# A change to a kernel

A Trainium2 kernel in raw Bass. Each change is traced through the code before it is run; then its result is given, and at the end why.

## The inputs

From the reference program:

~~~python
D_MODEL = 1024
BATCH = 1
SEQ = 512
DEPTH = 2
N_A = DEPTH // 2
N_B = DEPTH - N_A
RET_HEADS = 4
RET_DK = D_MODEL // RET_HEADS
RET_DV = 2 * RET_DK
RET_CHUNK = 128
RET_ROT_BASE = 10000.0
NSA_HEADS = 16
NSA_GROUPS = 4
NSA_HD = D_MODEL // NSA_HEADS
NSA_REP = NSA_HEADS // NSA_GROUPS
L_CMP = 32
CMP_STRIDE = 16
L_SLC = 64
N_SELECT = 16
WINDOW = 512
CMP_HIDDEN = 4 * NSA_HD
Q_BLOCK = 128
ROPE_THETA = 500000.0
ROPE_DIMS = NSA_HD // 4
D_FF = -(-(8 * D_MODEL) // (3 * 256)) * 256
EPS = 1e-6
NEG = -1e30
BIG = 1e9
kernel_name = 'yoco_retnet_nsa_hybrid'
_drawn_inputs = setup_inputs
def setup_inputs(seed: int = 0) -> dict:
    key = jax.random.key(seed)
    ks = jax.random.split(key, 20)
    f32 = jnp.float32
    ret_in = 2 * RET_HEADS * RET_DK + 2 * RET_HEADS * RET_DV
    nsa_in = NSA_HEADS * NSA_HD + 3 * NSA_HEADS
    def w(k, shape, fan_in):
        return jax.random.normal(k, shape, f32) * (fan_in ** -0.5)
    def gain(k, shape):
        return 1.0 + 0.05 * jax.random.normal(k, shape, f32)
    return {
        'x': jax.random.normal(ks[0], (BATCH, SEQ, D_MODEL), f32),
        'norms': gain(ks[1], (DEPTH, 4, D_MODEL)),
        'ret_w_in': w(ks[2], (N_A, D_MODEL, ret_in), D_MODEL),
        'ret_gn': gain(ks[3], (N_A, RET_HEADS * RET_DV)),
        'ret_w_out': w(ks[4], (N_A, RET_HEADS * RET_DV, D_MODEL), RET_HEADS * RET_DV),
        'nsa_w_in': w(ks[5], (N_B, D_MODEL, nsa_in), D_MODEL),
        'nsa_w_out': w(ks[6], (N_B, NSA_HEADS * NSA_HD, D_MODEL), NSA_HEADS * NSA_HD),
        'kv_norm': gain(ks[7], (D_MODEL,)),
        'w_kv': w(ks[8], (D_MODEL, 6 * NSA_GROUPS * NSA_HD), D_MODEL),
        'cmp_pos_k': 0.1 * jax.random.normal(ks[9], (L_CMP, NSA_HD), f32),
        'cmp_pos_v': 0.1 * jax.random.normal(ks[10], (L_CMP, NSA_HD), f32),
        'cmp_w1_k': w(ks[11], (L_CMP * NSA_HD, CMP_HIDDEN), L_CMP * NSA_HD),
        'cmp_w2_k': w(ks[12], (CMP_HIDDEN, NSA_HD), CMP_HIDDEN),
        'cmp_w1_v': w(ks[13], (L_CMP * NSA_HD, CMP_HIDDEN), L_CMP * NSA_HD),
        'cmp_w2_v': w(ks[14], (CMP_HIDDEN, NSA_HD), CMP_HIDDEN),
        'ffn_w_in': w(ks[15], (DEPTH, D_MODEL, 2 * D_FF), D_MODEL),
        'ffn_w_out': w(ks[16], (DEPTH, D_FF, D_MODEL), D_FF),
    }
def setup_inputs(seed=0):
    import zlib
    import numpy as np
    out = dict(_drawn_inputs(seed))
    spreads = {}
    factors = {'cmp_pos_k': 4.803}
    for name, (base, spread) in spreads.items():
        noise = np.random.default_rng([zlib.crc32(name.encode()), seed]).standard_normal(out[name].shape)
        drawn = base * np.exp(spread * noise) if base else spread * noise
        out[name] = __import__('jax').numpy.asarray(drawn.astype(out[name].dtype))
    for name, factor in factors.items():
        out[name] = (out[name] * factor).astype(out[name].dtype)
    return out
~~~

## The kernel

This version passes the check below. Parts that the changes do not touch are left out, as marked.

~~~python
from contextlib import ExitStack
import numpy as np
import concourse.bass as bass
from concourse import mybir
F32 = mybir.dt.float32
F32R = mybir.dt.float32r
BF16 = mybir.dt.bfloat16
ALU = mybir.AluOpType
ACT = mybir.ActivationFunctionType
AX = mybir.AxisListType
P = 128
D = 1024
T = 512
TT = T // P
KD = D // P
W = 512
RH, DK, DV = 4, 256, 512
NH, NG, REP, HD = 16, 4, 4, 64
FF = 2816
FJ = FF // 256
KF = FF // P
NCMP = 31
CB = 32
LP = 16
ROT = 8
EPS = 1e-6
NEG = -1e30
RAW = 8
RING = 4
U_RET = 0
U_RO = U_RET + RH * 3 * KD
U_FI = [U_RO + 2 * 16, 0]
U_FO = [U_FI[0] + FJ * KD, 0]
U_KV = U_FO[0] + 2 * KF
U_Q0 = U_KV + 3 * KD
U_CMP = U_Q0 + KD
U_Q1 = U_CMP + LP
U_NO = U_Q1 + KD
U_FI[1] = U_NO + 2 * KD
U_FO[1] = U_FI[1] + FJ * KD
U_END = U_FO[1] + 2 * KF
SET_A, SET_B = 0, 4
# ... lines 43 to 72 left out
def lay_out_columns(norms, kv_norm, ret_gn, cmp_pos_k, cmp_pos_v):
    rows = [norms[0, 0], norms[0, 2], norms[1, 0], norms[1, 2], kv_norm, ret_gn[0]]
    cols = [r.reshape(-1, P).T for r in rows]
    cols += [p.reshape(LP, P).T for p in (cmp_pos_k, cmp_pos_v)]
    return np.ascontiguousarray(np.concatenate(cols, axis=1))
def yoco_kernel(nc, x, norms, ret_w_in, ret_w_out, nsa_w_in, nsa_w_out, w_kv,
                cmp_w1_k, cmp_w2_k, cmp_w1_v, cmp_w2_v, ffn_w_in, ffn_w_out, feature_columns,
                c_ret, c_decay, c_causal, c_small, out):
    with ExitStack() as ctx:
        def sb(name, shape, dt=F32, stack=ctx):
            return stack.enter_context(nc.sbuf_tensor(name, shape, dt))
        def sem(name):
            return ctx.enter_context(nc.semaphore(name))
# ... lines 86 to 89 left out
        work = sb("work", [P, 8, W])
# ... lines 91 to 100 left out
        base = sb("base", [P, 4, TT])
# ... lines 102 to 126 left out
            mv = sb("mv", [P, TT, 2], F32, s)
            gvar = sb("gvar", [P, 3, TT], F32, s)
        with ExitStack() as s:
            yT = sb("yT", [P, 2, 16, T], F32R, s)
        with ExitStack() as s:
            hT_f = sb("hT_f", [P, 2, KD, T], F32R, s)
            aT = sb("aT", [P, 2, KF, T], F32R, s)
        with ExitStack() as s:
            kvT = sb("kvT", [P, 2, KD, T], F32R, s)
# ... lines 136 to 156 left out
            blank = s.enter_context(nc.sbuf_tensor("over_cT", [P, 8 * T], F32))
# ... lines 158 to 167 left out
            oT = sb("oT", [P, 2, KD, T], F32R, s)
# ... lines 169 to 177 left out
        o_acc = normed_v
        ps = ctx.enter_context(nc.psum_tensor("ps", [P, 8, W], F32))
        names = """consts_in tables_in gain_in nsa_in w_hi w_lo w_used
            norm_sq norm_std norm_rstd normed hT_psum hT_hi hT_lo
            tile_out post_sq post_base post_std post_rstd post_gain x_ready masks casts
            rot_prod rot_sum qk_hi qk_lo v_hi v_lo s_full s_dec s_hi s_lo
            g_silu o_full o_bn o_mv o_var o_std o_rstd o_cent y_done yT_psum yT_hi yT_lo
            ff_silu ff_a ff_hi ff_lo
            kv_v kv_k rope_prod rope_done kd_hi kd_lo gw_hi gw_lo gate_full gate_done
            tp_full tp_act tp_dve shifted b_hi b_lo q_copied qs_hi qs_lo
            gate_sig gate_T_full hid_done hid_T_full hid_k_done rep_zero rep_done ckz_zero ckz_done cT_full cT_act cT_dve ck_full ck_hi ck_lo cv_full cv_done
            cs_full cs_masked cs_max cs_sub cs_exp cs_sum cs_inv cs_some cs_coef cs_tp cs_pT cs_pv o_cmp
            sc_full max_done exp_done pt_full pt_act pt_dve pv_done l_inv a_coef a_scaled a_pair o_added
            oT_psum oT_hi oT_lo stored""".split()
        S = {n: sem(n) for n in names}
# ... lines 193 to 195 left out
        T_LAG, V_LAG = 3, 5
        def by_act(n):
            return n % 3 == 0
        def copies(n, act_copies):
            return sum(by_act(m) == act_copies for m in range(n + 1))
        def plus(c, it, per):
            return c if it is None else c + it * per
        @block.sync
        def _(sp):
            def load(u, src, it=None, per=0, cols=1):
                if u >= RAW or it is not None:
                    sp.wait_ge(S["w_lo"], plus(u - RAW + 1, it, per))
                dst = raw[:, u % RAW, :]
                if cols > 1:
                    dst = dst.rearrange("p (c n) -> p c n", c=cols)
                sp.dma_start(dst, src).then_inc(raw_in[u % RAW], 16)
            ret = ret_w_in[0].rearrange("(k p) n -> p k n", p=P)
            ret_qk = ret[:, :, 0:2 * RH * DK].rearrange("p k (c n) -> p k c n", c=2)
            def head_loads(h, it):
                for k in range(KD):
                    load(k, ret_qk[:, k, :, bass.ds(h * DK, DK)], it, 24, cols=2)
                for part in range(2):
                    col = 2 * RH * DK + part * RH * DV
                    for k in range(KD):
                        load(KD * (part + 1) + k, ret[:, k, bass.ds(h * DV + col, DV)], it, 24)
# ... lines 221 to 225 left out
            def out_loads(u0, w, tiles):
                v = w.rearrange("(k p) n -> p k n", p=P)
                for half in range(2):
                    for k in range(tiles):
                        load(u0 + half * tiles + k, v[:, k, half * W:(half + 1) * W])
            out_loads(U_RO, ret_w_out[0], 16)
            def ffn_loads(layer):
                v = ffn_w_in[layer].rearrange("(k p) (c n) -> p k c n", p=P, c=2)
                u0 = U_FI[layer]
                with sp.Fori(0, FJ) as b:
                    for k in range(KD):
                        load(u0 + k, v[:, k, :, bass.ds(b * 256, 256)], b, KD, cols=2)
                out_loads(U_FO[layer], ffn_w_out[layer], KF)
# ... lines 239 to 260 left out
            def gain_load(i):
                layer, n = i // 2, 1 + 2 * (i % 2)
                pool.dma_start(gain_row[:], norms[layer, n:n + 1, :].broadcast_to([P, D])).then_inc(S["gain_in"], 16)
            gain_load(0)
            pool.wait_ge(S["consts_in"], 32)
            nc.gpsimd.tensor_copy(ident_b[:], ident).then_inc(S["y_done"], 1)
# ... lines 267 to 304 left out
                nc.gpsimd.tensor_tensor(o, o, otmp[:, 0, :], ALU.add).then_inc(S["o_added"], 1)
# ... lines 306 to 308 left out
        def _(act):
            A = nc.scalar.activation
            def hi(u, it=None, per=0):
                act.wait_ge(raw_in[u % RAW], plus(16 * (u // RAW + 1), it, 16 * (per // RAW)))
                if u >= RING:
                    act.wait_ge(S["w_used"], plus(u - 3, it, per))
                A(whi[:, u % RING, :], raw[:, u % RAW, :], ACT.Copy).then_inc(S["w_hi"], 1)
            def x_squares(j, t):
                A(normed_v[:, t, :], xs[:, t, :], ACT.Square, scale=D ** -0.5, accum_out=means[:, j, t:t + 1]
                  ).then_inc(S["norm_sq"], 1)
                act.wait_ge(S["norm_sq"], 4 * j + t + 1)
                A(std[:, j, t:t + 1], means[:, j, t:t + 1], ACT.Sqrt, bias=eps[:, 0:1]).then_inc(S["norm_std"], 1)
            def hT_hi(j, dests):
                if j == 0:
                    act.wait_ge(S["consts_in"], 32)
                for k in range(KD):
                    act.wait_ge(S["hT_psum"], 8 * j + k + 1)
                    for dst, gain in dests:
                        ins = A(dst[:, 0, k, :], ps[:, SET_B + k % 4, :], ACT.Copy,
                                scale=gains[:, gain, k:k + 1])
                    ins.then_inc(S["hT_hi"], 1)
            def half_square(i, half, t):
                A(normed_v[:, t, half * W:(half + 1) * W], ps[:, (SET_B, SET_A)[half] + t, :], ACT.Square,
                  scale=D ** -0.5, accum_out=halves[:, i, half, t:t + 1]).then_inc(S["post_sq"], 1)
            def out_phase(i, u0, tiles, before=None):
# ... lines 334 to 342 left out
                for t in range(TT + 1):
                    if t < TT:
                        if t < TT - 1:
                            act.wait_ge(S["tile_out"], 3 * i + t + 1)
                        else:
                            act.wait_ge(S["w_used"], u0 + 2 * tiles)
                        half_square(i, 1, t)
                        act.wait_ge(S["post_sq"], 8 * i + 5 + t)
# ... lines 351 to 370 left out
            with act.Fori(0, 2) as it:
                for p in range(2):
                    u0 = 24 * p
                    xb, yb = (SET_A, SET_B) if p == 0 else (SET_B, SET_A)
                    def n4(c):
                        return it * 8 + (4 * p + c)
                    for n in range(4, 12):
                        hi(u0 + n, it, 48)
                    for m in range(4):
                        act.wait_ge(S["rot_sum"], n4(m + 1))
                        A(qk_r[:, 0, m // 2, m % 2, :], work[:, 4 * (m // 2) + 2 * (m % 2), :], ACT.Copy
                          ).then_inc(S["qk_hi"], 1)
                    for n in range(12, 20):
                        hi(u0 + n, it, 48)
                    act.wait_ge(S["w_used"], it * 48 + (u0 + 16))
                    for t in range(TT):
                        A(v_r[:, 0, t, :], ps[:, yb + t, :], ACT.Copy).then_inc(S["v_hi"], 1)
                    at_col = 0
                    for j in range(TT):
                        w = T - j * P
                        act.wait_ge(S["s_dec"], n4(j + 1))
                        A(dec_r[:, 0, at_col:at_col + w], work[:, j, 0:w], ACT.Copy).then_inc(S["s_hi"], 1)
                        at_col += w
                    for n in range(20, 28):
                        hi(u0 + n, it, 48)
                    act.wait_ge(S["w_used"], it * 48 + (u0 + 24))
                    act.wait_ge(S["y_done"], n4(1))
                    for t in range(TT):
                        A(gate_r[:, t, :], ps[:, yb + t, :], ACT.Silu).then_inc(S["g_silu"], 1)
                    act.wait_ge(S["o_var"], it * 2 + (p + 1))
                    A(gvar[:, 1, :], gvar[:, 0, :], ACT.Sqrt).then_inc(S["o_std"], 1)
            def yT_hi(k):
                act.wait_ge(S["yT_psum"], k + 1)
                A(yT[:, 0, k, :], ps[:, SET_A + k % 4, :], ACT.Copy, scale=ret_gain[:, k:k + 1]
                  ).then_inc(S["yT_hi"], 1)
            for k in range(4):
                yT_hi(k)
            out_phase(0, U_RO, 16, yT_hi)
            def ffn(layer):
                hT_hi(1 + 2 * layer, [(hT_f, 1 + 2 * layer)])
                f0 = FJ * layer
                u0 = U_FI[layer]
                def job(b, par, first=False, it=None):
                    bank = SET_A if par % 2 == 0 else SET_B
                    q = par % 2
                    for n in range(4, 12):
                        hi(u0 + 8 * b + n, it, 16)
                    act.wait_ge(S["w_used"], plus(u0 + 8 * b + 8, it, 16))
                    if not first:
                        act.wait_ge(S["ff_a"], plus(2 * (f0 + b - 1), it, 4))
                    for f in range(2):
                        A(work[:, 2 * q + f, :], ps[:, bank + f, :], ACT.Silu).then_inc(S["ff_silu"], 1)
                    for f in range(2):
                        act.wait_ge(S["ff_a"], plus(2 * (f0 + b) + f + 1, it, 4))
                        if it is None:
                            dst = aT[:, 0, 2 * b + f, :]
                        else:
                            dst = aT[:, 0, bass.ds(it * 4 + (2 * b + f), 1), :]
                        A(dst, work[:, 4 + 2 * q + f, :] if it is None else work[:, 4 + 2 * q + f:5 + 2 * q + f, :],
                          ACT.Copy).then_inc(S["ff_hi"], 1)
                job(0, 0, True)
                job(1, 1, True)
                with act.Fori(0, 4) as it:
                    job(2, 0, it=it)
                    job(3, 1, it=it)
                job(10, 0)
                nc.scalar.preload_act_table(ACT.Sqrt)
                out_phase(1 + 2 * layer, U_FO[layer], KF)
            ffn(0)
            hT_hi(2, [(kvT, 4), (hT_n, 2)])
            def v_copies(c):
                bank = (SET_A, SET_B, SET_A)[c]
                act.wait_ge(S["w_used"], U_KV + KD * (c + 1))
                for t in range(TT):
                    dst = v_tok0[:, t, 256:512] if c == 0 else v_all[:, c - 1, t, :]
                    A(dst, ps[:, bank + t, 256:512], ACT.Copy).then_inc(S["kv_v"], 1)
            def tp_dst(m):
                if m < 8:
                    return cT[0:HD, m, :], HD
                if m < 24:
                    c, g, part = (m - 8) // 8, (m - 8) % 8 // 2, m % 2
                    return kT2[:, c, g, part, :], P
                return qT2[:, m - 24, :], P
            def tp_items(lo_m, hi_m):
                for m in range(lo_m, hi_m):
                    if m % 2 == 1:
                        dst, n = tp_dst(m)
                        act.wait_ge(S["tp_full"], m + 1)
                        A(dst, ps[0:n, (SET_A if m < 8 else SET_B) + m % 4, :], ACT.Copy).then_inc(S["tp_act"], 1)
            for n in range(4, 12):
                hi(U_KV + n)
            v_copies(0)
            for n in range(12, 16):
                hi(U_KV + n)
            for n in range(16, 20):
                hi(U_KV + n)
            v_copies(1)
            tp_items(0, 8)
            act.wait_ge(S["nsa_in"], 16 * 4)
            A(gwhi[:], gw[:], ACT.Copy).then_inc(S["gw_hi"], 1)
            for n in range(20, 28):
                hi(U_KV + n)
            v_copies(2)
            act.wait_ge(S["shifted"], 16)
            for n in range(8):
                hi(U_Q0 + 4 + n)
                for m in range(4 * n, 4 * n + 4):
                    kv_i, lp = divmod(m, LP)
                    A(bT[:, 0, kv_i, lp, :].rearrange("p (g n) -> p g n", g=NG),
                      cT[:, kv_i * 4:kv_i * 4 + 4, 2 * lp:2 * lp + 481:16], ACT.Identity,
                      bias=pos_sb[:, kv_i, lp:lp + 1]).then_inc(S["b_hi"], 1)
            def q_copies(j, bank):
                act.wait_ge(S["w_used"], (U_Q0, U_Q1)[j] + KD)
                for t in range(TT):
                    A(q_tok[:, j, t, :], ps[:, bank + t, :], ACT.Copy, scale=HD ** -0.5).then_inc(S["q_copied"], 1)
            def qs_hi(j):
                act.wait_ge(S["rope_done"], 2 * (4 + j))
                for t in range(TT):
                    A(qs[:, t, :, 0, :], q_tok[:, j, t, :].rearrange("p (h d) -> p h d", h=8), ACT.Copy
                      ).then_inc(S["qs_hi"], 1)
# ... lines 491 to 496 left out
            for n in range(16):
                hi(U_CMP + 4 + n)
                if n < 8:
                    c, t = divmod(n, TT)
                    act.wait_ge(S["rope_done"], 2 * (c + 2))
                    A(kd[:, c, t, :, 0, :].rearrange("p g (u d) -> p g u d", u=2),
                      k_tok[:, c, t, :].rearrange("p (g d) -> p g d", g=NG).unsqueeze(2)
                      .broadcast_to([P, NG, 2, HD]), ACT.Copy).then_inc(S["kd_hi"], 1)
                if n == 8:
                    qs_hi(0)
# ... lines 507 to 532 left out
            def p_copy(n):
                w = (n // 32 + 1) * P
                act.wait_ge(S["pt_full"], n + 1)
                if n >= 4:
                    act.wait_ge(S["pv_done"], n - 3)
                A(probT[:, n % 4, 0:w], ps[:, 4 + n % 2, 0:w], ACT.Copy).then_inc(S["pt_act"], 1)
# ... lines 539 to 550 left out
            def oT_hi(k):
                act.wait_ge(S["oT_psum"], k + 1)
                A(oT[:, 0, k, :], ps[:, SET_A + k % 4, :], ACT.Copy).then_inc(S["oT_hi"], 1)
# ... lines 554 to 559 left out
        def _(dve):
            V = nc.vector
            def lo(u, it=None, per=0):
                dve.wait_ge(S["w_hi"], plus(u + 1, it, per))
                V.tensor_tensor(wlo[:, u % RING, :], raw[:, u % RAW, :], whi[:, u % RING, :].bitcast(F32),
                                ALU.subtract).then_inc(S["w_lo"], 1)
            def normalise(j, t):
                dve.wait_ge(S["norm_std"], 4 * j + t + 1)
                V.reciprocal(rstd[:, j, t:t + 1], std[:, j, t:t + 1]).then_inc(S["norm_rstd"], 1)
                dve.wait_ge(S["norm_rstd"], 4 * j + t + 1)
                V.tensor_scalar(normed_v[:, t, :], xs[:, t, :], rstd[:, j, t:t + 1], None, ALU.mult
                                ).then_inc(S["normed"], 1)
            def hT_lo(j, dests):
                for k in range(KD):
                    dve.wait_ge(S["hT_hi"], 8 * j + k + 1)
                    for dst, gain in dests:
                        ins = V.scalar_tensor_tensor(
                            out=dst[:, 1, k, :], in0=ps[:, SET_B + k % 4, :], scalar=gains[:, gain, k:k + 1],
                            in1=dst[:, 0, k, :].bitcast(F32), op0=ALU.mult, op1=ALU.subtract)
                    ins.then_inc(S["hT_lo"], 1)
            def gained(i, half, t):
                V.tensor_tensor(normed_v[:, t, half * W:(half + 1) * W], ps[:, (SET_B, SET_A)[half] + t, :],
                                gain_row[:, half * W:(half + 1) * W], ALU.mult).then_inc(S["post_gain"], 1)
# ... lines 583 to 617 left out
            dve.wait_ge(S["tables_in"], 48)
            V.tensor_copy(causal_b[:], causal).then_inc(S["o_cent"], 1)
            with dve.Fori(0, 2) as it:
                for p in range(2):
                    u0 = 24 * p
                    xb, yb = (SET_A, SET_B) if p == 0 else (SET_B, SET_A)
                    def n4(c):
                        return it * 8 + (4 * p + c)
                    def n1(c=1):
                        return it * 2 + (p + c)
                    for n in range(4, 12):
                        lo(u0 + n, it, 48)
                    dve.wait_ge(S["w_used"], it * 48 + (u0 + 8))
                    dve.wait_ge(S["y_done"], n4(1))
                    for m in range(2):
                        a, b = ps[:, xb + 2 * m, :], ps[:, xb + 2 * m + 1, :]
                        for n, (src, f) in enumerate(((a, 0), (b, 1), (a, 1), (b, 0))):
                            V.tensor_tensor(work[:, 4 * m + n, :], src, rot_tab[:, f, :], ALU.mult
                                            ).then_inc(S["rot_prod"], 1)
                        dve.wait_ge(S["rot_prod"], it * 16 + (8 * p + 4 * m + 4))
                        V.tensor_tensor(work[:, 4 * m, :], work[:, 4 * m, :], work[:, 4 * m + 1, :], ALU.subtract
                                        ).then_inc(S["rot_sum"], 1)
                        V.tensor_tensor(work[:, 4 * m + 2, :], work[:, 4 * m + 2, :], work[:, 4 * m + 3, :],
                                        ALU.add).then_inc(S["rot_sum"], 1)
                    for m in range(4):
                        dve.wait_ge(S["qk_hi"], n4(m + 1))
                        V.tensor_tensor(qk_r[:, 1, m // 2, m % 2, :], work[:, 4 * (m // 2) + 2 * (m % 2), :],
                                        qk_r[:, 0, m // 2, m % 2, :].bitcast(F32), ALU.subtract
                                        ).then_inc(S["qk_lo"], 1)
                    for n in range(12, 20):
                        lo(u0 + n, it, 48)
                    for t in range(TT):
                        dve.wait_ge(S["v_hi"], n4(t + 1))
                        V.tensor_tensor(v_r[:, 1, t, :], ps[:, yb + t, :], v_r[:, 0, t, :].bitcast(F32),
                                        ALU.subtract).then_inc(S["v_lo"], 1)
                    dve.wait_ge(S["s_full"], n1())
# ... lines 654 to 659 left out
                    for j in range(TT):
                        w = T - j * P
                        dve.wait_ge(S["s_hi"], n4(j + 1))
                        V.tensor_tensor(dec_r[:, 1, at_col:at_col + w], work[:, j, 0:w],
                                        dec_r[:, 0, at_col:at_col + w].bitcast(F32), ALU.subtract
                                        ).then_inc(S["s_lo"], 1)
                        at_col += w
                    for n in range(20, 28):
                        lo(u0 + n, it, 48)
                    dve.wait_ge(S["o_full"], n1())
                    for t in range(TT):
                        V.bn_stats(bn[:, t, :], ps[:, xb + t, :]).then_inc(S["o_bn"], 1)
                    for t in range(TT):
                        dve.wait_ge(S["o_bn"], n4(t + 1))
                        dve.nop(nofuse=True)
                        V.bn_aggr(mv[:, t, :], bn[:, t, :]).then_inc(S["o_mv"], 1)
                    dve.wait_ge(S["o_mv"], n4(TT))
                    V.tensor_scalar(gvar[:, 0, :], mv[:, :, 1], EPS, None, ALU.add).then_inc(S["o_var"], 1)
                    dve.wait_ge(S["o_std"], n1())
                    V.reciprocal(gvar[:, 2, :], gvar[:, 1, :]).then_inc(S["o_rstd"], 1)
                    dve.wait_ge(S["o_rstd"], n1())
                    for t in range(TT):
                        V.tensor_scalar(work[:, 4 + t, :], ps[:, xb + t, :], mv[:, t, 0:1], gvar[:, 2, t:t + 1],
                                        ALU.subtract, ALU.mult).then_inc(S["o_cent"], 1)
            def yT_lo(k):
                dve.wait_ge(S["yT_hi"], k + 1)
                V.scalar_tensor_tensor(out=yT[:, 1, k, :], in0=ps[:, SET_A + k % 4, :],
                                       scalar=ret_gain[:, k:k + 1], in1=yT[:, 0, k, :].bitcast(F32),
                                       op0=ALU.mult, op1=ALU.subtract).then_inc(S["yT_lo"], 1)
            for k in range(4):
                yT_lo(k)
            out_phase(0, U_RO, 16, yT_lo)
            def ffn(layer):
                u0 = U_FI[layer]
                hT_lo(1 + 2 * layer, [(hT_f, 1 + 2 * layer)])
                f0 = FJ * layer
                def job(b, par, it=None):
                    bank = SET_A if par % 2 == 0 else SET_B
                    q = par % 2
                    for n in range(4, 12):
                        lo(u0 + 8 * b + n, it, 16)
                    for f in range(2):
                        dve.wait_ge(S["ff_silu"], plus(2 * (f0 + b) + f + 1, it, 4))
                        V.tensor_tensor(work[:, 4 + 2 * q + f, :], ps[:, bank + 2 + f, :], work[:, 2 * q + f, :],
                                        ALU.mult).then_inc(S["ff_a"], 1)
                    for f in range(2):
                        dve.wait_ge(S["ff_hi"], plus(2 * (f0 + b) + f + 1, it, 4))
                        if it is None:
                            a_hi, a_lo, src = aT[:, 0, 2 * b + f, :], aT[:, 1, 2 * b + f, :], work[:, 4 + 2 * q + f, :]
                        else:
                            k = bass.ds(it * 4 + (2 * b + f), 1)
                            a_hi, a_lo, src = aT[:, 0, k, :], aT[:, 1, k, :], work[:, 4 + 2 * q + f:5 + 2 * q + f, :]
                        V.tensor_tensor(a_lo, src, a_hi.bitcast(F32), ALU.subtract).then_inc(S["ff_lo"], 1)
                job(0, 0)
                job(1, 1)
                with dve.Fori(0, 4) as it:
                    job(2, 0, it)
                    job(3, 1, it)
                job(10, 0)
                out_phase(1 + 2 * layer, U_FO[layer], KF)
            ffn(0)
            hT_lo(2, [(kvT, 4), (hT_n, 2)])
            def rope(buf, heads, r):
                v = buf.rearrange("p t (h d) -> p t h d", d=HD)
                a, b = v[:, :, :, 0:ROT], v[:, :, :, ROT:2 * ROT]
                cos = rope_tab[:, 0].unsqueeze(2).broadcast_to([P, TT, heads, ROT])
                sin = rope_tab[:, 1].unsqueeze(2).broadcast_to([P, TT, heads, ROT])
                t = [rope_t[:, n, 0:TT * heads * ROT].rearrange("p (t h e) -> p t h e", t=TT, h=heads)
                     for n in range(4)]
                for n, (src, f) in enumerate(((a, cos), (b, sin), (a, sin), (b, cos))):
                    V.tensor_tensor(t[n], src, f, ALU.mult).then_inc(S["rope_prod"], 1)
                dve.wait_ge(S["rope_prod"], 4 * (r + 1))
                V.tensor_tensor(a, t[0], t[1], ALU.subtract).then_inc(S["rope_done"], 1)
                V.tensor_tensor(b, t[2], t[3], ALU.add).then_inc(S["rope_done"], 1)
            def kv_job(c):
                bank = (SET_A, SET_B, SET_A)[c]
                dst = v_tok0[:, :, 0:256] if c == 0 else k_tok[:, c - 1]
                for t in range(TT):
                    dve.wait_ge(S["kv_v"], 4 * c + t + 1)
                    V.tensor_copy(dst[:, t, :], ps[:, bank + t, 0:256]).then_inc(S["kv_k"], 1)
                dve.wait_ge(S["kv_k"], 4 * (c + 1))
                rope(dst, NG, c)
            def tp_items(lo_m, hi_m):
                for m in range(lo_m, hi_m):
                    if m % 2 == 0:
                        if m < 8:
                            dst, n = cT[0:HD, m, :], HD
                        elif m < 24:
                            dst, n = kT2[:, (m - 8) // 8, (m - 8) % 8 // 2, 0, :], P
                        else:
                            dst, n = qT2[:, m - 24, :], P
                        dve.wait_ge(S["tp_full"], m + 1)
                        V.tensor_copy(dst, ps[0:n, (SET_A if m < 8 else SET_B) + m % 4, :]).then_inc(S["tp_dve"], 1)
            for n in range(4, 12):
                lo(U_KV + n)
            kv_job(0)
            for n in range(12, 20):
                lo(U_KV + n)
            kv_job(1)
            tp_items(0, 8)
            dve.wait_ge(S["gw_hi"], 1)
            V.tensor_tensor(gwlo[:], gw[:], gwhi[:].bitcast(F32), ALU.subtract).then_inc(S["gw_lo"], 1)
            for n in range(20, 28):
                lo(U_KV + n)
            kv_job(2)
            for n in range(8):
# ... lines 766 to 775 left out
            def qs_lo(j):
                for t in range(TT):
                    dve.wait_ge(S["qs_hi"], 4 * j + t + 1)
                    V.tensor_tensor(qs[:, t, :, 1, :], q_tok[:, j, t, :].rearrange("p (h d) -> p h d", h=8),
                                    qs[:, t, :, 0, :].bitcast(F32), ALU.subtract).then_inc(S["qs_lo"], 1)
# ... lines 781 to 852 left out
            def p_copy(n):
                w = (n // 32 + 1) * P
                dve.wait_ge(S["pt_full"], n + 1)
                if n >= 4:
                    dve.wait_ge(S["pv_done"], n - 3)
                V.tensor_copy(probT[:, n % 4, 0:w], ps[:, 4 + n % 2, 0:w]).then_inc(S["pt_dve"], 1)
# ... lines 859 to 886 left out
            def oT_lo(k):
                dve.wait_ge(S["oT_hi"], k + 1)
                V.tensor_tensor(oT[:, 1, k, :], ps[:, SET_A + k % 4, :], oT[:, 0, k, :].bitcast(F32),
                                ALU.subtract).then_inc(S["oT_lo"], 1)
# ... lines 891 to 895 left out
        def _(pe):
            M = nc.tensor.matmul
            def unit(u, it=None, per=0):
                pe.wait_ge(S["w_lo"], plus(u + 1, it, per))
            def rows(bank, h, k, u, t, start, stop):
                r = u % RING
                a_hi, a_lo = h[:, 0, k, t * P:(t + 1) * P], h[:, 1, k, t * P:(t + 1) * P]
                M(ps[:, bank + t, :], a_hi, whi[:, r, :], start=start, stop=False)
                M(ps[:, bank + t, :], a_hi, wlo[:, r, :], start=False, stop=False)
                return M(ps[:, bank + t, :], a_lo, whi[:, r, :], start=False, stop=stop)
            def by_token(bank, h, k, u, start, stop):
                for t in range(TT):
                    last = rows(bank, h, k, u, t, start, stop)
                last.then_inc(S["w_used"], 1)
            def by_feature(bank, h, k, u, start, stop):
                r = u % RING
                for f in range(4):
                    c = slice(f * P, (f + 1) * P)
                    M(ps[:, bank + f, :], whi[:, r, c], h[:, 0, k, :], start=start, stop=False)
                    M(ps[:, bank + f, :], whi[:, r, c], h[:, 1, k, :], start=False, stop=False)
                    last = M(ps[:, bank + f, :], wlo[:, r, c], h[:, 0, k, :], start=False, stop=stop)
                last.then_inc(S["w_used"], 1)
            def job(kind, bank, h, u0, it=None, per=0, parts=None):
                for k in range(KD):
                    unit(u0 + k, it, per)
                    if parts is not None:
                        pe.wait_ge(S["hT_lo"], parts + k + 1)
                    kind(bank, h, k, u0 + k, k == 0, k == KD - 1)
            def h_tile(k, t):
                return nc.tensor.transpose(ps[:, SET_B + k % 4, t * P:(t + 1) * P],
                                           normed_v[:, t, k * P:(k + 1) * P], ident)
            def pre_norm(j):
                if j == 0:
                    pe.wait_ge(S["consts_in"], 32)
                for t in range(TT):
                    pe.wait_ge(S["normed"], 4 * j + t + 1)
                    for k in range(4):
                        last = h_tile(k, t)
                        if t == TT - 1:
                            last.then_inc(S["hT_psum"], 1)
                for k in range(4, KD):
                    pe.wait_ge(S["hT_lo"], 8 * j + k - 3)
                    for t in range(TT):
                        last = h_tile(k, t)
                    last.then_inc(S["hT_psum"], 1)
            def turn(src, k, name):
                for t in range(TT):
                    last = nc.tensor.transpose(ps[:, SET_A + k % 4, t * P:(t + 1) * P],
                                               src[:, t, k * P:(k + 1) * P], ident)
                last.then_inc(S[name + "_psum"], 1)
            def out_proj(h, u0, tiles, name, base, src=None):
                for half in range(2):
                    bank = (SET_B, SET_A)[half]
                    for k in range(tiles - 4 * half):
                        u = u0 + half * tiles + k
                        unit(u)
                        if half == 0:
                            pe.wait_ge(S[name + "_lo"], base + k + 1)
                        elif k == 0:
                            pe.wait_ge(S[name + "_lo"], base + tiles)
                        by_token(bank, h, k, u, k == 0, k == tiles - 1)
                        if src is not None and half == 0 and k + 4 < tiles:
                            turn(src, k + 4, name)
                unit(u0 + 2 * tiles - 1)
                for t in range(TT):
                    for k in range(tiles - 4, tiles):
                        last = rows(SET_A, h, k, u0 + tiles + k, t, k == 0, k == tiles - 1)
                        if t == TT - 1:
                            last.then_inc(S["w_used"], 1)
                    if t < TT - 1:
                        last.then_inc(S["tile_out"], 1)
            pre_norm(0)
            with pe.Fori(0, 2) as it:
                for p in range(2):
                    u0 = 24 * p
                    xb, yb = (SET_A, SET_B) if p == 0 else (SET_B, SET_A)
                    def n4(c):
                        return it * 8 + (4 * p + c)
                    if p == 1:
                        pe.wait_ge(S["g_silu"], n4(0))
                    job(by_feature, xb, hT_r, u0, it, 48, parts=0)
                    pe.wait_ge(S["o_cent"], n4(1))
                    job(by_token, yb, hT_r, u0 + 8, it, 48)
                    pe.wait_ge(S["qk_lo"], n4(4))
                    for j in range(TT):
                        for n, (a, b) in enumerate(((0, 0), (0, 1), (1, 0))):
# ... lines 982 to 985 left out
                    last.then_inc(S["s_full"], 1)
                    pe.wait_ge(S["v_lo"], n4(4))
                    job(by_token, yb, hT_r, u0 + 16, it, 48)
                    pe.wait_ge(S["s_lo"], n4(4))
                    for i in range(TT):
                        for j in range(i + 1):
                            c0 = j * T - P * (j * (j - 1) // 2) + (i - j) * P
                            for n, (a, b) in enumerate(((0, 0), (0, 1), (1, 0))):
                                last = M(ps[:, xb + i, :], dec_r[:, a, c0:c0 + P], v_r[:, b, j, :],
                                         start=(j == 0 and n == 0), stop=(j == i and n == 2))
                    last.then_inc(S["o_full"], 1)
                pe.wait_ge(S["g_silu"], it * 8 + 8)
            pe.wait_ge(S["y_done"], 13)
            for k in range(4):
                turn(y, k, "yT")
            pe.wait_ge(S["o_cent"], 17)
            pe.wait_ge(S["y_done"], 17)
            out_proj(yT, U_RO, 16, "yT", 0, y)
            def ffn(layer):
                j = 1 + 2 * layer
                pre_norm(j)
                u0, f0 = U_FI[layer], FJ * layer
                job(by_feature, SET_A, hT_f, u0, parts=8 * j)
                job(by_feature, SET_B, hT_f, u0 + 8)
                with pe.Fori(0, 4) as it:
                    for q in range(2):
                        pe.wait_ge(S["ff_a"], it * 4 + 2 * (f0 + q + 1))
                        job(by_feature, (SET_A, SET_B)[q], hT_f, u0 + 16 + 8 * q, it, 16)
                pe.wait_ge(S["ff_a"], 2 * (f0 + 9))
                job(by_feature, SET_A, hT_f, u0 + 80)
                pe.wait_ge(S["ff_a"], 2 * (f0 + 10))
                out_proj(aT, U_FO[layer], KF, "ff", KF * layer)
            ffn(0)
            pre_norm(2)
            job(by_token, SET_A, kvT, U_KV, parts=16)
            job(by_token, SET_B, kvT, U_KV + 8)
            def items(lo_m, hi_m):
                for m in range(lo_m, hi_m):
                    if m - 4 >= lo_m:
                        pe.wait_ge(S["tp_act" if m % 2 else "tp_dve"], (m - 4) // 2 + 1)
                    for t in range(TT):
                        if m < 8:
                            src, n = v_tok0[:, t, (m // 4) * 256 + (m % 4) * HD:][:, 0:HD], HD
                        elif m < 24:
                            src, n = kd[:, (m - 8) // 8, t, (m - 8) % 8 // 2, m % 2, :].bitcast(F32), P
                        else:
                            src, n = qs[:, t, (m - 24) % 8].rearrange("p a d -> p (a d)").bitcast(F32), P
                        last = nc.tensor.transpose(ps[0:n, (SET_A if m < 8 else SET_B) + m % 4, t * P:(t + 1) * P],
                                                   src, ident)
                    last.then_inc(S["tp_full"], 1)
# ... lines 1036 to 1138 left out
            def where(n):
                ig, u = divmod(n, 8)
                i, g = divmod(ig, NG)
                return i, g, u // REP, u % REP, ig, u
            def scores(n):
                i, g, b, r, ig, u = where(n)
                w = (i + 1) * P
                if n >= 4:
                    pe.wait_ge(S["exp_done"], n - 3)
                q = qT2[:, g * REP + r, i * P:(i + 1) * P]
                M(ps[:, n % 4, 0:w], q, kT2[:, b, g, 0, 0:w], start=True, stop=False)
                M(ps[:, n % 4, 0:w], q, kT2[:, b, g, 1, 0:w], start=False, stop=False)
                M(ps[:, n % 4, w - P:w], ident_b[:], causal_b[:], start=False, stop=True).then_inc(S["sc_full"], 1)
            def copied(n):
                pe.wait_ge(S["pt_act" if by_act(n) else "pt_dve"], copies(n, by_act(n)))
            def turn_probs(n):
                pe.wait_ge(S["exp_done"], n + 1)
                if n >= 2:
                    copied(n - 2)
                for j in range(n // 32 + 1):
                    last = nc.tensor.transpose(ps[:, 4 + n % 2, j * P:(j + 1) * P], prob[:, n % 4, j * P:(j + 1) * P],
                                               ident)
                last.then_inc(S["pt_full"], 1)
            def values(n):
                i, g, b, r, ig, u = where(n)
                copied(n)
                if u == 0 and ig >= 2:
                    pe.wait_ge(S["a_scaled"], ig - 1)
                for j in range(i + 1):
                    last = M(ps[:, 6 + ig % 2, u * HD:(u + 1) * HD], probT[:, n % 4, j * P:(j + 1) * P],
                             v_all[:, b, j, g * HD:(g + 1) * HD], start=(j == 0), stop=(j == i))
                last.then_inc(S["pv_done"], 1)
# ... lines 1171 to 1174 left out
                if n < 128:
                    scores(n)
                if T_LAG <= n < 128 + T_LAG:
                    turn_probs(n - T_LAG)
                if n >= V_LAG:
                    values(n - V_LAG)
            pe.wait_ge(S["o_added"], TT * NG)
            for k in range(4):
                turn(o_acc, k, "oT")
            out_proj(oT, U_NO, KD, "oT", 0, o_acc)
            ffn(1)
_INS = ['x', 'norms', 'ret_w_in', 'ret_w_out', 'nsa_w_in', 'nsa_w_out', 'w_kv', 'cmp_w1_k', 'cmp_w2_k', 'cmp_w1_v', 'cmp_w2_v', 'ffn_w_in', 'ffn_w_out']
_OUTS = [((1, T, D), 'float32')]
def kernel(**inputs):
    import numpy as _np
    import concourse.bacc as _bacc
# ... lines 1191 to 1198 left out
    for name, a in feeds:
        arrays[f"in_{name}_dram"] = a
        args.append(nc.dram_tensor(f"in_{name}_dram", a.shape, _mybir.dt.from_np(a.dtype), kind="ExternalInput").ap())
    for i, (shape, dtype) in enumerate(_OUTS):
        dt = _mybir.dt.from_np(_np.dtype(dtype))
        args.append(nc.dram_tensor(f"out_{i}_dram", shape, dt, kind="ExternalOutput").ap())
# ... lines 1205 to 1209 left out
~~~

## The check

Each version is built for the chip and then run in the instruction-level simulator with its race detector on. The run must end, and the outputs must be finite and agree with the reference within bounds. A version can fail by a data race, a semaphore race, a deadlock, NaN or inf, wrong values, a read of memory that it has not written, or a refusal by the build. The simulator fills memory that was never written with NaN and refuses most reads of bytes that still belong to an earlier tile. The race detector takes semaphore waits and drains, with what follows from them, as order. Queue order serves between TensorE's matmuls and transposes, except in the row-tile case below; on another engine it does not order a compute instruction's write after an earlier compute instruction's read, whatever the distance. It also counts as data races, when nothing orders them, two engines on one PSUM bank and 32-partition quadrant, reads included; two matmuls from different row tiles of one tiling mode into one bank and quadrant; and two Pool instructions in which different Q7 cores both read or both write the same 16 partitions, the cores being counted from each operand's start partition. A wait on an engine's compute instruction covers its earlier compute instructions. Most reads of SBUF or PSUM bytes last written under another tensor's name are refused, padding included.

## Change 1, to the kernel above

~~~diff
--- before.py
+++ after.py
@@ -181,7 +181,7 @@
             norm_sq norm_std norm_rstd normed hT_psum hT_hi hT_lo
             tile_out post_sq post_base post_std post_rstd post_gain x_ready masks casts
             rot_prod rot_sum qk_hi qk_lo v_hi v_lo s_full s_dec s_hi s_lo
-            g_silu o_full o_bn o_mv o_var o_std o_rstd o_cent y_done yT_psum yT_hi yT_lo
+            g_silu o_full o_copied o_bn o_mv o_var o_std o_rstd o_cent y_done yT_psum yT_hi yT_lo
             ff_silu ff_a ff_hi ff_lo
             kv_v kv_k rope_prod rope_done kd_hi kd_lo gw_hi gw_lo gate_full gate_done
             tp_full tp_act tp_dve shifted b_hi b_lo q_copied qs_hi qs_lo
@@ -377,10 +377,13 @@
                     for n in range(4, 12):
                         hi(u0 + n, it, 48)
                     for m in range(4):
+                        if m == 2:
+                            hi(u0 + 12, it, 48)
+                            hi(u0 + 13, it, 48)
                         act.wait_ge(S["rot_sum"], n4(m + 1))
                         A(qk_r[:, 0, m // 2, m % 2, :], work[:, 4 * (m // 2) + 2 * (m % 2), :], ACT.Copy
                           ).then_inc(S["qk_hi"], 1)
-                    for n in range(12, 20):
+                    for n in range(14, 20):
                         hi(u0 + n, it, 48)
                     act.wait_ge(S["w_used"], it * 48 + (u0 + 16))
                     for t in range(TT):
@@ -397,6 +400,9 @@
                     act.wait_ge(S["y_done"], n4(1))
                     for t in range(TT):
                         A(gate_r[:, t, :], ps[:, yb + t, :], ACT.Silu).then_inc(S["g_silu"], 1)
+                    for t in range(TT):
+                        act.wait_ge(S["o_bn"], n4(t + 1))
+                        A(work[:, 4 + t, :], ps[:, xb + t, :], ACT.Copy).then_inc(S["o_copied"], 1)
                     act.wait_ge(S["o_var"], it * 2 + (p + 1))
                     A(gvar[:, 1, :], gvar[:, 0, :], ACT.Sqrt).then_inc(S["o_std"], 1)
             def yT_hi(k):
@@ -464,8 +470,8 @@
                 hi(U_KV + n)
             for n in range(16, 20):
                 hi(U_KV + n)
+            tp_items(0, 8)
             v_copies(1)
-            tp_items(0, 8)
             act.wait_ge(S["nsa_in"], 16 * 4)
             A(gwhi[:], gw[:], ACT.Copy).then_inc(S["gw_hi"], 1)
             for n in range(20, 28):
@@ -639,12 +645,15 @@
                                         ).then_inc(S["rot_sum"], 1)
                         V.tensor_tensor(work[:, 4 * m + 2, :], work[:, 4 * m + 2, :], work[:, 4 * m + 3, :],
                                         ALU.add).then_inc(S["rot_sum"], 1)
+                        if m == 0:
+                            lo(u0 + 12, it, 48)
+                    lo(u0 + 13, it, 48)
                     for m in range(4):
                         dve.wait_ge(S["qk_hi"], n4(m + 1))
                         V.tensor_tensor(qk_r[:, 1, m // 2, m % 2, :], work[:, 4 * (m // 2) + 2 * (m % 2), :],
                                         qk_r[:, 0, m // 2, m % 2, :].bitcast(F32), ALU.subtract
                                         ).then_inc(S["qk_lo"], 1)
-                    for n in range(12, 20):
+                    for n in range(14, 20):
                         lo(u0 + n, it, 48)
                     for t in range(TT):
                         dve.wait_ge(S["v_hi"], n4(t + 1))
@@ -679,7 +688,8 @@
                     V.reciprocal(gvar[:, 2, :], gvar[:, 1, :]).then_inc(S["o_rstd"], 1)
                     dve.wait_ge(S["o_rstd"], n1())
                     for t in range(TT):
-                        V.tensor_scalar(work[:, 4 + t, :], ps[:, xb + t, :], mv[:, t, 0:1], gvar[:, 2, t:t + 1],
+                        dve.wait_ge(S["o_copied"], n4(t + 1))
+                        V.tensor_scalar(work[:, 4 + t, :], work[:, 4 + t, :], mv[:, t, 0:1], gvar[:, 2, t:t + 1],
                                         ALU.subtract, ALU.mult).then_inc(S["o_cent"], 1)
             def yT_lo(k):
                 dve.wait_ge(S["yT_hi"], k + 1)
@@ -755,8 +765,8 @@
             kv_job(0)
             for n in range(12, 20):
                 lo(U_KV + n)
+            tp_items(0, 8)
             kv_job(1)
-            tp_items(0, 8)
             dve.wait_ge(S["gw_hi"], 1)
             V.tensor_tensor(gwlo[:], gw[:], gwhi[:].bitcast(F32), ALU.subtract).then_inc(S["gw_lo"], 1)
             for n in range(20, 28):
@@ -915,15 +925,22 @@
                     M(ps[:, bank + f, :], whi[:, r, c], h[:, 1, k, :], start=False, stop=False)
                     last = M(ps[:, bank + f, :], wlo[:, r, c], h[:, 0, k, :], start=False, stop=stop)
                 last.then_inc(S["w_used"], 1)
-            def job(kind, bank, h, u0, it=None, per=0, parts=None):
+            def job(kind, bank, h, u0, it=None, per=0, parts=None, norm=None):
                 for k in range(KD):
                     unit(u0 + k, it, per)
                     if parts is not None:
                         pe.wait_ge(S["hT_lo"], parts + k + 1)
                     kind(bank, h, k, u0 + k, k == 0, k == KD - 1)
+                    if norm is not None and k + 4 < KD:
+                        h_rest(norm, k + 4)
             def h_tile(k, t):
                 return nc.tensor.transpose(ps[:, SET_B + k % 4, t * P:(t + 1) * P],
                                            normed_v[:, t, k * P:(k + 1) * P], ident)
+            def h_rest(j, k):
+                pe.wait_ge(S["hT_lo"], 8 * j + k - 3)
+                for t in range(TT):
+                    last = h_tile(k, t)
+                last.then_inc(S["hT_psum"], 1)
             def pre_norm(j):
                 if j == 0:
                     pe.wait_ge(S["consts_in"], 32)
@@ -933,17 +950,12 @@
                         last = h_tile(k, t)
                         if t == TT - 1:
                             last.then_inc(S["hT_psum"], 1)
-                for k in range(4, KD):
-                    pe.wait_ge(S["hT_lo"], 8 * j + k - 3)
-                    for t in range(TT):
-                        last = h_tile(k, t)
-                    last.then_inc(S["hT_psum"], 1)
             def turn(src, k, name):
                 for t in range(TT):
                     last = nc.tensor.transpose(ps[:, SET_A + k % 4, t * P:(t + 1) * P],
                                                src[:, t, k * P:(k + 1) * P], ident)
                 last.then_inc(S[name + "_psum"], 1)
-            def out_proj(h, u0, tiles, name, base, src=None):
+            def out_proj(h, u0, tiles, name, base, src=None, late=None):
                 for half in range(2):
                     bank = (SET_B, SET_A)[half]
                     for k in range(tiles - 4 * half):
@@ -955,16 +967,21 @@
                             pe.wait_ge(S[name + "_lo"], base + tiles)
                         by_token(bank, h, k, u, k == 0, k == tiles - 1)
                         if src is not None and half == 0 and k + 4 < tiles:
+                            if k == late[1]:
+                                pe.wait_ge(late[0], late[2])
                             turn(src, k + 4, name)
-                unit(u0 + 2 * tiles - 1)
                 for t in range(TT):
                     for k in range(tiles - 4, tiles):
+                        if t == 0:
+                            unit(u0 + tiles + k)
                         last = rows(SET_A, h, k, u0 + tiles + k, t, k == 0, k == tiles - 1)
                         if t == TT - 1:
                             last.then_inc(S["w_used"], 1)
                     if t < TT - 1:
                         last.then_inc(S["tile_out"], 1)
             pre_norm(0)
+            for k in range(4, KD):
+                h_rest(0, k)
             with pe.Fori(0, 2) as it:
                 for p in range(2):
                     u0 = 24 * p
@@ -998,14 +1015,14 @@
             pe.wait_ge(S["y_done"], 13)
             for k in range(4):
                 turn(y, k, "yT")
-            pe.wait_ge(S["o_cent"], 17)
-            pe.wait_ge(S["y_done"], 17)
-            out_proj(yT, U_RO, 16, "yT", 0, y)
+            pe.wait_ge(S["o_copied"], 16)
+            out_proj(yT, U_RO, 16, "yT", 0, y, (S["y_done"], 8, 17))
             def ffn(layer):
                 j = 1 + 2 * layer
                 pre_norm(j)
                 u0, f0 = U_FI[layer], FJ * layer
-                job(by_feature, SET_A, hT_f, u0, parts=8 * j)
+                job(by_feature, SET_A, hT_f, u0, parts=8 * j, norm=j)
+                pe.wait_ge(S["hT_lo"], 8 * j + 8)
                 job(by_feature, SET_B, hT_f, u0 + 8)
                 with pe.Fori(0, 4) as it:
                     for q in range(2):
@@ -1017,7 +1034,8 @@
                 out_proj(aT, U_FO[layer], KF, "ff", KF * layer)
             ffn(0)
             pre_norm(2)
-            job(by_token, SET_A, kvT, U_KV, parts=16)
+            job(by_token, SET_A, kvT, U_KV, parts=16, norm=2)
+            pe.wait_ge(S["hT_lo"], 24)
             job(by_token, SET_B, kvT, U_KV + 8)
             def items(lo_m, hi_m):
                 for m in range(lo_m, hi_m):
@@ -1178,10 +1196,11 @@
                     turn_probs(n - T_LAG)
                 if n >= V_LAG:
                     values(n - V_LAG)
-            pe.wait_ge(S["o_added"], TT * NG)
+            pe.wait_ge(S["o_added"], TT * NG - 2)
             for k in range(4):
                 turn(o_acc, k, "oT")
-            out_proj(oT, U_NO, KD, "oT", 0, o_acc)
+            pe.wait_ge(S["a_scaled"], TT * NG)
+            out_proj(oT, U_NO, KD, "oT", 0, o_acc, (S["o_added"], 2, TT * NG))
             ffn(1)
 _INS = ['x', 'norms', 'ret_w_in', 'ret_w_out', 'nsa_w_in', 'nsa_w_out', 'w_kv', 'cmp_w1_k', 'cmp_w2_k', 'cmp_w1_v', 'cmp_w2_v', 'ffn_w_in', 'ffn_w_out']
 _OUTS = [((1, T, D), 'float32')]
~~~

### Trace

1. The hunks in order:
 - Names: `o_copied` is added.
 - ACT retention: `hi(u0+12)` and `hi(u0+13)` move ahead of the third `qk_hi`. Four new Copies go from PSUM `xb+t` to `work[:, 4+t]` and increment `o_copied`.
 - ACT and DVE KV part: `tp_items(0, 8)` moves ahead of `v_copies(1)` and `kv_job(1)`.
 - DVE: `lo(u0+12)` and `lo(u0+13)` move earlier. The centring reads `work` instead of PSUM.
 - PE: transposes 4..7 of norms 1 to 3 move into `job` through `h_rest`. In `out_proj`, `unit` waits are per k and a `late` wait is added. Waits around `yT`, `hT_lo`, `o_added` and `a_scaled` change.

2. Names. `o_copied` enters the list from which `S` is built. Its only incrementer is ACT, 4 per phase and 16 in all. The waits are `n4(t+1)` on DVE and 16 on PE, so the counts agree.

3. Can the early `hi`/`lo` deadlock? Take it=0, p=0, u0=0.
 - ACT does hi 4..11, waits `rot_sum` 1 and 2, then calls hi(12), which needs `w_used` 9.
 - PE unit 8 needs `w_lo` 9, from the DVE range 4..11, and `o_cent` n4(1)=1, from the `causal_b` copy. Neither depends on `qk_hi`.
 - DVE finishes m=0 (`rot_sum` 2), then lo(12) waits `w_hi` 13, which ACT reaches after `qk_hi` 2.
 - ACT's hi(13) needs `w_used` 10 and precedes its wait for `rot_sum` 3. DVE does m=1, then lo(13).
 - The raw load of unit 13 needs `w_lo` 6.
 There is no cycle. The unit order 11, 12, 13, 14 is kept on both engines, and p=1 and it=1 add only constants.

4. Are the new copies ordered? In phase 0, ACT waits `o_bn` t+1, so `bn_stats` has left bank `xb+t` before ACT reads it. DVE may then be reading bank t+1, which is another bank. The DVE completion also covers its earlier `qk_lo` reads of work rows 4 and 6 and its rotary writes. Pool's read of rows 4..7 from the previous phase is covered by `act.wait_ge(S["y_done"], n4(1))`, printed above the Silus: 1 at first, 5 in the second phase, 13 in the last.

5. Does PE overwrite `xb` before the copy ends? In p=1, `yb` is the old `xb` (SET_A), and PE waits `o_cent` n4(1)=5. DVE reached it after `o_copied` 4. In it=1, p=0 SET_A is the target, last read by the Silus and closed by `g_silu` 8. SET_B waits `o_cent` 9. The centring is in place with one SBUF tensor input, and `o_rstd` and `o_mv` are waited.

6. After the loop, PE waits `y_done` 13, turns tiles 0..3 into SET_A (free by `g_silu` 16), then waits `o_copied` 16 before writing SET_B. ACT's last copy follows `o_bn` 16, so both readers are closed. Tiles 4..11 belong to heads 1 and 2, complete at 13. Tile 12 is turned at k=8, where `late` waits 17.

7. `yT` comes from a later stack than `mv` and `gvar`, so it may share bytes with retention buffers. Could `yT_hi(4..11)` overwrite something Pool still reads in head 3, such as `gate_r`? Tile 4 is turned after `yT_lo` 1, which DVE issues after its last `o_cent`, so DVE readers are done. PE readers are earlier in its own queue. Pool's reads of `gate_r` depend on addresses in left-out lines. The base version already wrote `yT` 0..3 at that point. This stays open.

8. `h_rest(norm, k+4)` waits 8j+k+1, exactly what `job` waited for unit k, and writes bank SET_B+k%4, whose two readers finished. The matmuls meanwhile write SET_A. All eight transposes are issued by k=3, needing only units 0..3. ACT and DVE start at unit 4 after `hT_hi`/`hT_lo`, so the first four were prepared earlier. No cycle. The SET_B job waits `hT_lo` 8j+8, or 24.

9. Tail of `out_proj`: k = tiles-4..tiles-1 at t=0 waits `unit(u0+tiles+k)` just before `rows`. `w_lo` is cumulative, and later t reuse the same slots. `w_used` still comes at t=3 in the same order.

10. `tp_items(0, 8)` earlier: ACT and DVE have both finished units through U_KV+19, which PE's second job frees by `w_used` U_KV+16. `tp_full` needs PE's items(0, 8), whose sources in `v_tok0` come from `v_copies(0)` and `kv_job(0)`. SET_A is read by these, SET_B by the copies moved behind. PE's own wait before items(0, 8) is left out. If it required `rope_done` 4 there would be a cycle, but the operands need only 2.

11. `o_added` 14 covers ig 0..13. Tiles 0..3 are groups 0 and 1, whose last is ig 13. At k=0 and 1, `turn` reads tiles 4 and 5, group 2, whose last is ig 14, needing 15. `late` waits 16 only at k=2. What orders ig 14? PE also waits `a_scaled` 16. Pool's printed line consumes `otmp[:, 0, :]`, an index that does not alternate with ig. If the scaling writes `otmp`, the scaling of ig 15 must follow the `o_added` of ig 14, so 15 is implied. The lines with that wait are left out. The printed shape favours closure without proving it.

12. PSUM at that point: score banks 0..3 are free since `turn_probs(127)` waited `exp_done` 128. Banks 4 and 5 are closed by `copied`, and banks 6 and 7 by `a_scaled` 16. `oT` is written while Pool may still read attention buffers. Its placement relative to them is left out.

13. No printed line shows a certain fault. The riskiest access is the turn of `o_acc` tiles 4 and 5, which appears closed by `pe.wait_ge(S["a_scaled"], TT * NG)` through the single `otmp` slot. Next come the aliases of `yT` and `oT`. If something fails, a data race is likeliest. The forecast is a pass.

Verdict before the run: it passes the check (chance of passing: 66 in 100).

### Result

The version passed the check.

## Why change 1 passed

A near version failed with a data race:

~~~text
PsumBankConflict: PSUM bank conflict (core 0): Activation READ(ps) and the earlier DVE READ(ps) both use PSUM bank 0, partitions 0-31, and nothing orders them: the earlier instruction is DVE instruction #75 and engine Activation is only synchronized with DVE instructions through #70.
Prior Instruction I-3604 : DVE BNStats wait:S[o_full]>=R[DVE_tmp_3550] out=[dt.float32@bn_set:[[24, 128], [1, 6]]] in=[dt.float32@ps_set:[[4096, 128], [1, 512]]]  update:S[o_bn]++1
[cut]
~~~

From that version to this one:

~~~diff
--- before.py
+++ after.py
@@ -380,8 +380,9 @@
                         if m == 2:
                             hi(u0 + 12, it, 48)
+                            hi(u0 + 13, it, 48)
                         act.wait_ge(S["rot_sum"], n4(m + 1))
                         A(qk_r[:, 0, m // 2, m % 2, :], work[:, 4 * (m // 2) + 2 * (m % 2), :], ACT.Copy
                           ).then_inc(S["qk_hi"], 1)
-                    for n in range(13, 20):
+                    for n in range(14, 20):
                         hi(u0 + n, it, 48)
                     act.wait_ge(S["w_used"], it * 48 + (u0 + 16))
@@ -400,6 +401,6 @@
                     for t in range(TT):
                         A(gate_r[:, t, :], ps[:, yb + t, :], ACT.Silu).then_inc(S["g_silu"], 1)
-                    act.wait_ge(S["o_full"], it * 2 + (p + 1))
                     for t in range(TT):
+                        act.wait_ge(S["o_bn"], n4(t + 1))
                         A(work[:, 4 + t, :], ps[:, xb + t, :], ACT.Copy).then_inc(S["o_copied"], 1)
                     act.wait_ge(S["o_var"], it * 2 + (p + 1))
@@ -1016,5 +1017,4 @@
                 turn(y, k, "yT")
             pe.wait_ge(S["o_copied"], 16)
-            pe.wait_ge(S["o_bn"], 16)
             out_proj(yT, U_RO, 16, "yT", 0, y, (S["y_done"], 8, 17))
             def ffn(layer):
~~~

The easiest place to break is the new ACT copy `A(work[:, 4 + t, :], ps[:, xb + t, :], ACT.Copy)`. It reads the bank that DVE's `V.bn_stats(bn[:, t, :], ps[:, xb + t, :])` also reads. The check states that two engines on one PSUM bank and 32-partition quadrant race, reads included. The Trainium skill's PSUM page says the same of the chip.

In the near version ACT waited only for `o_full`. That is PE's count, and it releases both readers together. The message matches: Activation READ and DVE BNStats READ on bank 0 are unordered, with BNStats waiting on `o_full` and incrementing `o_bn`. ACT was synchronized with DVE only through #70, while the statistic was #75. The copy as the ACT side is likely, since the printed part of the message does not name it.

Here `act.wait_ge(S["o_bn"], n4(t + 1))` holds copy t until statistic t has completed. DVE can then only be on later banks. Its centring reads `work` after `o_copied`, so it does not return to the bank.

This also makes `pe.wait_ge(S["o_copied"], 16)` sufficient before `out_proj` writes SET_B. The sixteenth copy follows `o_bn` 16, so the near version's separate PE wait on `o_bn` is implied.

The trace in hindsight. The forecast was right. Step 4 decided it: the per-bank `o_bn` wait puts each ACT copy after DVE's statistic. Steps 5 and 6 carried that to PE's later writes, with `o_cent` 5 and 9, `g_silu` 8 and `o_copied` 16, all of which recount correctly.



Steps 7, 10, 11 and 12 leaned on left-out lines. Step 11's single `otmp` slot argument was a guess from shape. The pass settles for the checker that tiles 4 and 5 are ordered after ig 14, that the earlier `tp_items(0, 8)` makes no cycle, and that `yT` and `oT` raise no race. It does not show which unseen lines do this, and it settles nothing about the chip.

To carry over. When a second engine is given a read of a PSUM bank that another engine already reads, check for a wait on the other reader's completion for that bank. A shared wait on the producer does not order the two readers.
